# A change to a kernel

A Trainium2 kernel in raw Bass. Each change is traced through the code before it is run; then its result is given, and at the end why.

## The inputs

From the reference program:

~~~python
D_MODEL = 1024
BATCH = 1
SEQ = 256
DEPTH = 1
DEC_BATCH = 8
DEC_SEQ = 1
PAST_LEN = 2048
PAGE_SIZE = 128
MLA_HEADS = 8
Q_LORA = 256
KV_LORA = 128
QK_NOPE = 128
QK_ROPE = 64
V_HEAD = 128
ROPE_THETA = 10000.0
ATTN_SCALE = (QK_NOPE + QK_ROPE) ** -0.5
Q_BLOCK = 128
GLA_HEADS = 4
GLA_DK = 128
GLA_DV = 256
GLA_RANK = 16
GLA_TAU = 16.0
GLA_CHUNK = 64
N_MEM = 256
MEM_HEADS = 4
MEM_HEAD_DIM = 128
N_EXPERTS = 32
TOP_K = 4
D_FF = 1024
SWIGLU_LIMIT = 7.0
SWIGLU_ALPHA = 1.702
EPS = 1e-6
MLA_V_WIDTH = MLA_HEADS * V_HEAD
GLA_K_WIDTH = GLA_HEADS * GLA_DK
GLA_V_WIDTH = GLA_HEADS * GLA_DV
MEM_WIDTH = MEM_HEADS * MEM_HEAD_DIM
IN_SPLITS = (Q_LORA, KV_LORA, QK_ROPE, GLA_K_WIDTH, GLA_K_WIDTH, GLA_V_WIDTH, GLA_V_WIDTH, GLA_RANK, D_MODEL, D_MODEL)
D_IN = Q_LORA + KV_LORA + QK_ROPE + 2 * GLA_K_WIDTH + 2 * GLA_V_WIDTH + GLA_RANK + 2 * D_MODEL
kernel_name = "hybrid_mla_gla_moe_decode_step"
~~~

The reference program's inputs, by name, type and shape:

~~~text
x_prompt: float32 [1, 256, 1024]
x_sample: float32 [8, 1, 1024]
cache_kv_latent: float32 [1, 160, 128, 128]
cache_k_rope: float32 [1, 160, 128, 64]
state_gla: float32 [1, 8, 4, 128, 256]
cache_mem_k: float32 [1, 8, 256, 4, 128]
cache_mem_v: float32 [1, 8, 256, 4, 128]
page_table: int32 [8, 16]
mem_prompt: float32 [1, 256, 1024]
g_attn: float32 [1, 1024]
w_in: float32 [1, 1024, 5584]
g_q: float32 [1, 256]
g_kv: float32 [1, 128]
w_uq: float32 [1, 256, 1536]
w_uk: float32 [1, 128, 8, 128]
w_uv: float32 [1, 128, 8, 128]
w_a2: float32 [1, 16, 512]
b_a: float32 [1, 512]
g_gla: float32 [1, 256]
w_o_mla: float32 [1, 1024, 1024]
w_o_gla: float32 [1, 1024, 1024]
w_out: float32 [1, 1024, 1024]
g_mem: float32 [1, 1024]
w_mk: float32 [1, 1024, 512]
w_mv: float32 [1, 1024, 512]
g_cross: float32 [1, 1024]
w_mq: float32 [1, 1024, 512]
w_mo: float32 [1, 512, 1024]
g_ffn: float32 [1, 1024]
w_router: float32 [1, 1024, 32]
b_router: float32 [1, 32]
w_gate_up: float32 [1, 32, 1024, 2048]
b_gate_up: float32 [1, 32, 2048]
w_down: float32 [1, 32, 1024, 1024]
b_down: float32 [1, 32, 1024]
g_final: float32 [1024]
~~~

## The kernel

This version passes the check below. Parts that the changes do not touch are left out, as marked.

~~~python
from contextlib import ExitStack
import numpy as np
import concourse.bass as bass
from concourse import mybir
ALU = mybir.AluOpType
ACT = mybir.ActivationFunctionType
F32 = mybir.dt.float32
I32 = mybir.dt.int32
U32 = mybir.dt.uint32
AX = mybir.AxisListType.X
P = 128
D = 1024
KC = D // P
PROMPT, SAMPLE = 256, 8
T = PROMPT + SAMPLE
TILES = [(0, 128), (128, 128), (256, 8)]
H_MLA, NOPE, ROPE, LORA = 8, 128, 64, 128
H_GLA, DK, DV, CH = 4, 128, 256, 64
NCH = PROMPT // CH
H_MEM, NMEM = 4, 256
NE, TOPK, DFF = 32, 4, 1024
CAP = 64
SEATS = CAP - SAMPLE
MAX_PASS = -(-PROMPT // SEATS)
PAST, PAGE, NPAGES = 2048, 128, 16
EPS = 1e-6
# ... lines 27 to 34 left out
GAINS = {"g_attn": 0, "g_mem": 8, "g_cross": 16, "g_ffn": 24, "g_final": 32, "g_q": 40, "g_kv": 42, "g_gla": 43, "b_a": 45}
# ... lines 36 to 112 left out
RING_SLOT = [0, 3, 1, 2, 0, 1, 2, 0, 1, 2, 0, 1, 2, 0, 1, 3, 1, 2, 0, 3, 1, 2, 0]
GATE_UP_SLOT = ((3, 4), (1, 5), (2, 0), (6, 7))
DOWN_SLOT = (8, 9)
LAST_DOWN_SLOT = (3, 1, 2, 6)
N_DOWN = NE - 1
# ... lines 118 to 120 left out
def build(nc, ins, outs, consts, gains):
# ... lines 122 to 124 left out
    (y_prompt, y_sample, o_lat_p, o_rope_p, o_state_p, o_memk_p, o_memv_p, o_lat_s, o_rope_s, o_state_s) = outs
    ctx = ExitStack()
    with ctx:
        sems = {}
        def S(name):
            if name not in sems:
                sems[name] = ctx.enter_context(nc.semaphore("s_" + name))
            return sems[name]
        def sb(name, n, dt=F32, p=P):
            return ctx.enter_context(nc.sbuf_tensor(name, [p, n], dt))
        B = [ctx.enter_context(nc.psum_tensor(f"bank{i}", [P, 512], F32)) for i in range(8)]
# ... lines 136 to 145 left out
        whole = sb("npass", 4, I32)
# ... lines 147 to 149 left out
        ident, ones = con("ident"), con("ones")
        def slot(n):
            if n < RING_SLOTS:
                return ring[:, n * SLOT:(n + 1) * SLOT]
            o = {6: MOE_END, 7: 0, 8: MOE_END + SLOT, 9: MOE_END + 2 * SLOT}[n]
            return A[:, o:o + SLOT]
# ... lines 156 to 162 left out
        h_T = resid[:].rearrange("p (c t) -> p c t", t=T)
# ... lines 164 to 177 left out
        rstd = small(T, T)
# ... lines 179 to 217 left out
        def wide_past_queries(a):
            rows = slice(32 * a, 32 * a + 32)
            bank = lin_bank("qb")[rows, :]
# ... lines 221 to 233 left out
        def w_ready(eng, name):
            n = RI[name]
            eng.wait_ge(S(f"slot{RING_SLOT[n]}_loaded"), 16 * (len(before_in_slot(n)) + 1))
# ... lines 237 to 263 left out
        def state_out(eng, i):
            eng.wait_ge(S(f"state_out{i}"), 16 * len(range(i, SAMPLE, NST)))
# ... lines 266 to 313 left out
        hT = moe_buf(512, P)
        sel = moe_buf(3 * 2 * CAP, 2 * CAP)
        wsel = moe_buf(3 * 2 * CAP, 2 * CAP)
        last_hT = xg[:, 0:4, :]
        pick_b = moe_buf(2 * CAP, CAP)
        curp, curw, cureye = moe_buf(12, 4), moe_buf(6, 2), moe_buf(4)
        wselT = moe_buf(T)
        mo_[0] = 10496
        y_rows = moe_buf(1024)
        b_gu = moe_buf(DFF // 2)
        eyes = moe_buf(36)
# ... lines 325 to 332 left out
        take = take_wide[:, NE:4 * NE].rearrange("p (t e) -> p t e", e=NE)
        logits, unpicked = (v.rearrange("p (t e) -> p t e", e=PADS + NE) for v in (up[:, 0:108], gate[:, 0:108]))
        weights = gate[:, 108:204].rearrange("p (t e) -> p t e", e=NE)
        top8 = up[:, 108:132].rearrange("p (t k) -> p t k", k=8)
# ... lines 337 to 343 stand in the diff
        def hn_part(i):
            tt, g = ROWS[i]
            n = TILES[tt][1]
# ... lines 347 to 351 left out
        def _(sp):
            def into(n, nk, cols):
                return slot(n)[:, 0:nk * cols].rearrange("p (c n) -> p c n", c=nk)
# ... lines 355 to 359 left out
            for half in range(2):
# ... lines 361 to 365 left out
            for n, (name, _) in enumerate(RING):
# ... lines 367 to 371 left out
                if name == "in_a":
                    dst = into(RING_SLOT[n], nk, cols)
                    sp.dma_start(dst[:, 0:KC // 2, :], src[:, 0:KC // 2, :]).then_inc(S("in_a_first_half"), 16)
                    sp.dma_start(dst[:, KC // 2:KC, :], src[:, KC // 2:KC, :]).then_inc(S(f"slot{RING_SLOT[n]}_loaded"), 16)
                else:
                    sp.dma_start(into(RING_SLOT[n], nk, cols), src).then_inc(S(f"slot{RING_SLOT[n]}_loaded"), 16)
# ... lines 378 to 382 left out
            def load_expert(n, rows, used=None):
                if used is not None:
                    sp.wait_ge(S(f"slot{n}_used"), used)
                sp.dma_start(slot(n).rearrange("p (c n) -> p c n", n=rows.shape[-1]), rows).then_inc(S(f"slot{n}_loaded"), 16)
# ... lines 387 to 390 left out
            def down_of(e, h):
                if isinstance(e, int):
                    return w_down[0, e].rearrange("(h p c) n -> p h c n", p=P, h=2)[:, h]
                return w_down[0, bass.ds(e, 1)].rearrange("o (h p c) n -> p (o h) c n", p=P, h=2)[:, h]
# ... lines 395 to 400 left out
            def loads_of_pass(p):
                if isinstance(p, int):
                    for j in range(2):
# ... lines 404 to 406 left out
                        sp.dma_start(first_half, gate_up_of(2, j)[:, 0:1, :]).then_inc(S(f"slot{n}_loaded"), 16)
                        sp.wait_ge(S(f"slot{n}_used"), 1)
                        sp.dma_start(second_half, gate_up_of(2, j)[:, 1:2, :]).then_inc(S(f"slot{n}_loaded"), 16)
# ... lines 410 to 414 left out
                with sp.Fori(1, NE // 4) as q:
                    load_gate_up(2 * q + 2, 0, p * (NE // 2 + 1) + q + 1, 0, 3)
                    load_down(2 * q, p * N_DOWN + 2 * q)
                    load_gate_up(2 * q + 2, 0, p * (NE // 2 + 1) + q + 1, 3, 4)
                    load_gate_up(2 * q + 3, 1, p * (NE // 2) + q + 1, 0, 3)
                    load_down(2 * q + 1, p * N_DOWN + 2 * q + 1)
                    load_gate_up(2 * q + 3, 1, p * (NE // 2) + q + 1, 3, 4)
                with sp.Fori(NE // 4, NE // 2 - 2) as q:
                    load_down(2 * q, p * N_DOWN + 2 * q)
                    load_gate_up(2 * q + 2, 0, p * (NE // 2 + 1) + q + 1)
                    load_down(2 * q + 1, p * N_DOWN + 2 * q + 1)
                    load_gate_up(2 * q + 3, 1, p * (NE // 2) + q + 1)
                q = NE // 2 - 2
                load_down(2 * q, p * N_DOWN + 2 * q)
                load_gate_up(2 * q + 2, 0, p * (NE // 2 + 1) + q + 1)
                load_down(2 * q + 1, p * N_DOWN + 2 * q + 1)
                load_gate_up(2 * q + 3, 1, p * (NE // 2) + q + 1)
# ... lines 432 to 438 stand in the diff
            load_expert(3, gate_up_of(0, 0))
            lin_full(sp, last_reader[1])
            load_expert(1, gate_up_of(0, 1))
# ... lines 442 to 445 left out
            load_expert(DOWN_SLOT[0], down_of(0, 0))
# ... lines 447 to 458 left out
            load_expert(DOWN_SLOT[1], down_of(0, 1))
            loads_of_pass(0)
            sp.wait_ge(S("npass"), 1)
            npass = sp.value_load(whole[0:1, 0:1], min_val=1, max_val=MAX_PASS)
            with sp.If(npass > 1):
                with sp.Fori(1, npass) as p:
                    load_gate_up(0, 0, p * (NE // 2 + 1))
                    load_gate_up(1, 1, p * (NE // 2))
                    load_down(0, p * N_DOWN)
                    loads_of_pass(p)
# ... lines 469 to 481 stand in the diff
                .then_inc(S("pages_loaded"), 16)
            for b in range(8):
                j, g = b % 4, b // 4
# ... lines 485 to 492 left out
            pool.dma_start(b_r[:], b_router.to_broadcast([P, NE])).then_inc(S("small_loaded"), 16)
# ... lines 494 to 534 left out
            def widen_values(b):
                if b >= 4:
                    pool.wait_ge(S("kv_sample"), 2 * (b - 3))
                pool.dma_start(v_wide[b % 4], v_rows[b:b + 1, :].to_broadcast([P, H_GLA * DV])).then_inc(S(f"lat{b % 4}"), 16)
# ... lines 539 to 589 left out
            pool.wait_ge(S("y_rows"), 4)
            pool.dma_start(y_rows[0:32, :], b_down[0]).then_inc(S("biases"), 16)
# ... lines 592 to 597 left out
        def _(pe):
# ... lines 599 to 804 left out
            def pair_scores(k):
# ... lines 806 to 813 left out
                for qb, cols in QUERY_BLOCKS:
                    for odd in range(2):
                        half = slice(ROPE * odd, ROPE * odd + ROPE)
# ... lines 817 to 881 left out
            def chunk_scores(tt):
                pe.wait_ge(S("gla_qk"), 1)
                open_bank(f"A{tt}")
                for h in range(H_GLA):
                    for odd in range(2):
                        t0 = P * tt + CH * odd
# ... lines 888 to 1075 left out
            def turn_row_tile(i):
                tt, g = ROWS[i]
                t0, n = TILES[tt]
# ... lines 1079 to 1084 left out
            for k in range(KC):
                pe.wait_ge(S("gained"), KC + k + 1)
# ... lines 1087 to 1091 left out
            mm.then_inc(S("square_sums"), 1)
# ... lines 1093 to 1104 left out
            nc.tensor.matmul(ranks[:, 0:2 * NE], con("before"), take_wide[:, NE:3 * NE], start=False, stop=False)
            nc.tensor.matmul(ranks[:, 2 * NE:3 * NE], ones, take[:, 0, :], start=False, stop=True).then_inc(S("product_full"), 1)
            lin_done(pe, "lt2")
            def gather(half, first=0, last=4, bank=None):
                bank = B[2 + 3 * half] if bank is None else bank
# ... lines 1110 to 1117 left out
            def gate_up_rows(first, last, e, p, q):
                for k in range(first, last):
                    n = GATE_UP_SLOT[k // 2][e]
                    if k % 2 == 0:
                        pe.wait_ge(S(f"slot{n}_loaded"), 16 * (p * (NE // 2 + 1 - e) + q + 1 + earlier_loads(n, p, q)))
# ... lines 1123 to 1126 left out
                    if k % 2:
                        mm.then_inc(S(f"slot{n}_used"), 1)
                    elif k in (0, 2) and e == 0 and isinstance(p, int) and isinstance(q, int) and q == 0:
                        mm.then_inc(S("first_row_used"), 1)
            def bias_rows(e):
                for q in range(4):
                    nc.tensor.matmul(B[q // 2][CAP * (q % 2):CAP * (q % 2) + CAP, :], pick_b[32 * q:32 * q + 32, e, :], b_gu[32 * q:32 * q + 32, :],
                                     start=True, stop=False)
            def turn_hidden(n):
                pe.wait_ge(S("hidden"), n + 1)
                for i in range(4):
                    mm = nc.tensor.transpose(B[3][:, 128 * i:128 * i + 128], up.rearrange("p (a c) -> p c a", c=4)[:, i, :], ident)
                mm.then_inc(S("hidden_turned"), 1)
            def down_product(k, weights, hidden=hT, bank=B[4]):
                for half in range(2):
                    mm = nc.tensor.matmul(bank[CAP * half:CAP * half + CAP, :], hidden[:, k % 4, CAP * (k // 4):CAP * (k // 4) + CAP],
                                          weights[:, 512 * half:512 * half + 512], start=(k == 0), stop=(k == KC - 1))
# ... lines 1144 to 1150 stand in the diff
                for c in range(4):
                    mm = down_product(4 * h + c, slot(j)[:, D * c:D * c + D])
                mm.then_inc(S(f"slot{j}_used"), 1)
            def down_rows(n, p, e):
# ... lines 1155 to 1165 stand in the diff
                pe.wait_ge(S("weights_copied"), m + 1)
                for c in range(first, last):
                    if c >= 3:
                        pe.wait_ge(S("added"), 8 * m + c - 2)
                    nc.tensor.matmul(B[5 + c % 3][:, 0:T], y_rows[:, 128 * c:128 * c + 128], wselT, start=True, stop=True)\
                        .then_inc(S("scattered"), 1)
# ... lines 1172 to 1174 left out
            def expert_pair(q, p, first, last=False):
# ... lines 1176 to 1178 left out
                if not (first and isinstance(m, int)):
# ... lines 1180 to 1218 left out
                scatter(m, 3 if at_beginning else 0, 5)
                gate_up_rows(4, KC, 1, p, q)
                scatter(m, 5, KC)
# ... lines 1222 to 1227 left out
            def turn_weights(m):
                pe.wait_ge(S("weighted"), m + 1)
                for tt, (t0, k) in enumerate(TILES):
                    mm = nc.tensor.transpose(B[6][:, t0:t0 + k], wsel[0:k, tt, :], ident[0:k, 0:k])
                mm.then_inc(S("weights_turned"), 1)
            def last_expert(q, p):
# ... lines 1234 to 1242 stand in the diff
                gate_up_rows(4, KC, 1, p, q)
                rows_of_residual(1)
                down_half(0, n, p, 2 * q)
                turn_hidden(n + 1)
# ... lines 1247 to 1253 stand in the diff
            pe.wait_ge(S("bias_picked"), 1)
            bias_rows(0)
            pe.wait_ge(S("rows_copied"), 6)
            for k in range(KC):
                mm = nc.tensor.transpose(B[4][:, 64 + SAMPLE * k:64 + SAMPLE * k + SAMPLE], hn_tok[0:SAMPLE, 2, P * k:P * k + P], ident[0:SAMPLE, 0:SAMPLE])
# ... lines 1259 to 1262 left out
            gather(0, 2, 4, B[6])
            def rows_of_residual(tt):
                t0, n = TILES[tt]
                for c in range(KC):
# ... lines 1267 to 1278 stand in the diff
                    expert_pair(q, p, False)
                expert_pair(NE // 2 - 1, p, False, True)
# ... lines 1281 to 1302 stand in the diff
            order = [0]
            steps = [0]
            def link(ins):
                steps[0] += 1
                ins.then_inc(S("act_step"), 1)
                act.wait_ge(S("act_step"), steps[0])
            def out(name, dst, func=ACT.Copy, m=P, width=T, src=None, **kw):
# ... lines 1310 to 1312 left out
                nc.scalar.activation(dst, lin_bank(name)[0:m, 0:width] if src is None else src, func, **kw).then_inc(S("product_out"), 1)
            def gain(c, n, name):
                act.wait_ge(S("resid_added"), KC * n + c + 1)
                nc.scalar.activation(late_T[:, c, :], h_T[:, c, :], ACT.Copy, scale=gT[:, GAINS[name] + c:GAINS[name] + c + 1]).then_inc(S("gained"), 1)
# ... lines 1317 to 1322 left out
            def root(k, dst):
                act.wait_ge(S("inverse"), k)
                nc.scalar.activation(dst, dst, ACT.Sqrt).then_inc(S("rstd"), 1)
            act.dma_start(gain_rows[0:N_GAINS, :], gains).then_inc(S("gains_loaded"), 16)
            act.dma_start(x_tok[0:SAMPLE, 2, :], x_sample[:, 0, :]).then_inc(S("x_loaded"), 16)
# ... lines 1328 to 1337 left out
            def root_of_rows(k, parts):
                act.wait_ge(S("inverse"), k)
                for cols, n in parts:
                    ins = nc.scalar.activation(row_sums[0:n, cols], row_sums[0:n, cols], ACT.Sqrt)
                ins.then_inc(S("rstd"), 1)
# ... lines 1343 to 1383 left out
            def past_exp(g):
                act.wait_ge(S("past_bias"), g + 1)
                nc.scalar.activation(past[g], PAST_BANK[g][:], ACT.Exp, bias=past_bias[:, g:g + 1], scale=ATTN_SCALE,
                                     accum_out=past_stat[:, 2 * g + 1:2 * g + 2]).then_inc(S("past_exp"), 1)
# ... lines 1388 to 1392 left out
            def early(*numbers):
                for n in numbers:
                    if n < len(EARLY):
                        group, c = EARLY[n][:2], int(EARLY[n][2])
                        dst = {"gv": gvT, "gq": gqT, "gk": gkT}[group]
# ... lines 1398 to 1405 left out
            def decay_step(u):
# ... lines 1407 to 1416 left out
                if u == 7:
                    nc.scalar.activation(ge[:, :, PROMPT:T], gla[:, :, PROMPT:T], ACT.Exp, scale=1.0 / 16).then_inc(S("decays"), 1)
# ... lines 1419 to 1421 left out
                if u == 9:
                    nc.scalar.activation(gb[:, :, 0:PROMPT], gb[:, :, 0:PROMPT], ACT.Exp, scale=-1.0 / 16).then_inc(S("k_factors"), 1)
# ... lines 1424 to 1427 left out
            def unit_exp(h):
                act.wait_ge(S("shifted"), h + 1)
                for qb, cols in QUERY_BLOCKS:
                    u = 2 * h + qb
                    ins = nc.scalar.activation(att[h % 2][:, cols], att[h % 2][:, cols], ACT.Exp, bias=nmx[:, u:u + 1],
                                               accum_out=nmx[:, 16 + u:17 + u])
# ... lines 1434 to 1470 left out
            def outer_products(b):
# ... lines 1472 to 1475 left out
                for half in range(2):
                    if b:
                        act.wait_ge(S("state_half"), 2 * b - 1 + half)
                    for h in (2 * half, 2 * half + 1):
                        ins = nc.scalar.activation(outer[half][:, DV * (h % 2):DV * (h % 2) + DV], v_wide[b % 4][:, DV * h:DV * h + DV], ACT.Copy,
                                                   scale=gkT[:, h, PROMPT + b:PROMPT + b + 1])
# ... lines 1482 to 1484 left out
            def chunk_product(n):
                h, odd = n // 2, n % 2
# ... lines 1487 to 1506 left out
            for n in range(4):
                tt, pair = n // 2, n % 2
                lin_full(act, f"go{n}")
                for j in range(2):
                    i = 2 * n + j
                    nc.scalar.activation(gla_out[:, i, 0:PROMPT], lin_bank(f"go{n}")[:, DV * j:DV * j + DV], ACT.Square,
                                         accum_out=gla_sum[:, i:i + 1]).then_inc(S("gla_squared"), 1)
# ... lines 1514 to 1519 left out
            for c in range(KC):
# ... lines 1521 to 1523 left out
                if c == 3:
                    for h in range(H_GLA):
                        if TI[f"gt{h}"] % 2:
                            act.wait_ge(S("turn_full"), TI[f"gt{h}"] + 1)
                            for j in range(2):
                                ins = nc.scalar.activation(gla_out[:, 2 * h + j, 0:PROMPT], turn_bank(f"gt{h}")[:, DV * j:DV * j + DV], ACT.Copy,
                                                           scale=gT[:, GAINS["g_gla"] + j:GAINS["g_gla"] + j + 1])
# ... lines 1531 to 1535 left out
            for c in range(KC):
# ... lines 1537 to 1539 left out
                if c == 2:
                    act.wait_ge(S("state_read"), 8)
                    nc.scalar.activation(o_smp_junk, SCORE_BANK[:, 0:DV], ACT.Square, accum_out=gla_sum[:, 8:9]).then_inc(S("o_sample_squared"), 1)
                    act.wait_ge(S("gla_inverse"), 2)
                    link(nc.scalar.activation(gla_scale[:, 8:9], gla_scale[:, 8:9], ACT.Sqrt))
                    nc.scalar.activation(o_smp, SCORE_BANK[:, 0:DV], ACT.Copy, scale=gla_scale[:, 8:9]).then_inc(S("o_sample"), 1)
# ... lines 1546 to 1582 left out
            nc.scalar.activation(xs_exp, xs_own, ACT.Exp, bias=xshift[:, 8:9], accum_out=xs_stat[:, 1:2]).then_inc(S("x_exped"), 1)
# ... lines 1584 to 1599 left out
            def row_tile_out(i):
                act.wait_ge(S("rows_turned"), i + 1)
                dst, src = hn_part(i)
                tt = ROWS[i][0]
                nc.scalar.activation(dst, src, ACT.Copy, scale=rstd_tok[0:TILES[tt][1], tt:tt + 1]).then_inc(S("rows_copied"), 1)
# ... lines 1605 to 1609 left out
            act.wait_ge(S("inverse"), 6)
            nc.scalar.activation(rstd_tok[:, 0:2], rstd_tok[:, 0:2], ACT.Sqrt)
            nc.scalar.activation(rstd_tok[0:SAMPLE, 2:3], rstd_tok[0:SAMPLE, 2:3], ACT.Sqrt).then_inc(S("rstd"), 1)
            act.wait_ge(S("rstd"), 6)
# ... lines 1614 to 1619 left out
            def seats_out(half, first, last, bank=None):
                bank = B[2 + 3 * half] if bank is None else bank
                nc.scalar.copy(xg[:, 4 * half + first:4 * half + last, :].rearrange("p k (e c) -> p k e c", e=2)[:, :, :, 0:SEATS],
                               bank[:].rearrange("p (k e c) -> p k e c", k=4, e=2)[:, first:last, :, 0:SEATS]).then_inc(S("x_pair"), 1)
            def gathered(g):
# ... lines 1625 to 1639 left out
                for half in range(2):
                    act.wait_ge(S("gathered"), 2 * g + half + 3)
                    seats_out(half, 0, 4)
            def hidden_out(n, dst=hT):
                act.wait_ge(S("hidden_turned"), n + 1)
                nc.scalar.copy(dst.rearrange("p a b -> p (a b)"), B[3][:]).then_inc(S("hT"), 1)
            def sigmoid(n):
# ... lines 1647 to 1660 stand in the diff
                if not first:
                    hidden_out(n - 1)
                sigmoid(n)
                if not first:
                    down_out(p, 2 * q - 1, 1)
# ... lines 1666 to 1670 left out
                nc.scalar.copy(wselT, B[6][:, 0:T]).then_inc(S("weights_copied"), 1)
                if last:
                    sigmoid(n + 1)
                    hidden_out(n + 1, last_hT)
                down_out(p, 2 * q, 0)
            def experts(p):
                gathered(p * (NE // 2))
                if isinstance(p, int) and TI["cwt"] % 2:
                    turn_out("cwt", [(wselT[0:NE, :], NE, (0, T))])
                expert_pair(0, p, True)
# ... lines 1681 to 1687 stand in the diff
            with act.If(npass > 1):
# ... lines 1689 to 1714 stand in the diff
            V = nc.vector
            steps = [0]
            def link(ins):
                steps[0] += 1
                ins.then_inc(S("dve_step"), 1)
                dve.wait_ge(S("dve_step"), steps[0])
            def turn_out(name, parts):
                assert TI[name] % 2 == 0, name
                dve.wait_ge(S("turn_full"), TI[name] + 1)
                for dst, m, (a, b) in parts:
                    ins = V.tensor_copy(dst, turn_bank(name)[0:m, a:b])
                ins.then_inc(S("turned_by_dve"), 1)
            def square(src, dst):
                V.tensor_tensor(dst, src, src, ALU.mult).then_inc(S("squares"), 1)
            def square_chunk(src, c, width):
                V.tensor_tensor(squares[:, c * width:(c + 1) * width], src, src, ALU.mult).then_inc(S("squares"), 1)
            def scale_by_rms(k, src, dst, gain, nchunk, width, dim, rs, groups=1):
                dve.wait_ge(S("square_sums"), k - 1)
# ... lines 1733 to 1735 left out
                V.reciprocal(rs[:, :, 0:width], rs[:, :, 0:width]).then_inc(S("inverse"), 1)
                dve.wait_ge(S("rstd"), k)
# ... lines 1738 to 1741 left out
            def inverse_of_mean(heads):
                link(V.tensor_scalar(gla_scale[:, heads], gla_sum[:, heads], 1.0 / DV, EPS, ALU.mult, ALU.add))
                V.reciprocal(gla_scale[:, heads], gla_scale[:, heads]).then_inc(S("gla_inverse"), 1)
            def inverse_of_squares(k, dim, rs):
                dve.wait_ge(S("square_sums"), k - 1)
                link(V.tensor_scalar(rs, B[4][:, 0:T], 1.0 / dim, EPS, ALU.mult, ALU.add))
                V.reciprocal(rs, rs).then_inc(S("inverse"), 1)
                dve.wait_ge(S("rstd"), k)
# ... lines 1750 to 1760 left out
            for c in range(KC):
                dve.wait_ge(S("x_gained"), c + 1)
                V.tensor_copy(h_T[:, c, :], X_BANK[c][:, 0:T]).then_inc(S("x_copied"), 1)
            dve.wait_ge(S("pages_loaded"), 144)
            V.tensor_copy(pages[0:16, :], page_numbers[0:16, :].bitcast(I32)).then_inc(S("pages"), 1)
            def inverse_of_rows_at_start(tiles, parts):
# ... lines 1767 to 1772 left out
                ins.then_inc(S("inverse"), 1)
            def input_out(name, dst):
                lin_full(dve, name)
                V.tensor_tensor(dst, lin_bank(name)[:, 0:T], rstd2[:, 0, :], ALU.mult).then_inc(S("product_out"), 1)
# ... lines 1777 to 1782 left out
            dve.wait_ge(S("rstd"), 2)
# ... lines 1784 to 1786 left out
            dve.wait_ge(S("square_sums"), 1)
# ... lines 1788 to 1798 left out
            for i in range(2):
                V.tensor_scalar(idx[:, :, i, :], SCORE_BANK[:, 0:16].rearrange("p (r b) -> p r b", r=2), con("within")[:, i:i + 1], 2.0, ALU.add, ALU.mult).then_inc(S("idx"), 1)
# ... lines 1801 to 1807 left out
            V.tensor_tensor(krT, krT, rotk, ALU.add).then_inc(S("roped"), 1)
# ... lines 1809 to 1827 left out
            V.tensor_tensor(q_pairs, q_pairs, q_turned, ALU.add).then_inc(S("roped"), 1)
# ... lines 1829 to 1833 left out
            for odd in range(2):
                half = slice(64 * odd, 64 * odd + 64)
                V.tensor_tensor(own_rope[half, :, odd:8:2], q_pairs[half, :, PROMPT:T].rearrange("p j b -> p b j"),
                                bc(krT[half, PROMPT:T, None], [64, 8, 4]), ALU.mult).then_inc(S("q_sample"), 1)
# ... lines 1838 to 2147 left out
            def pick_weights():
                dve.wait_ge(S("x_weights"), 1)
                V.tensor_tensor(weighed_pick, eyes[:, 0:32], bc(lin_bank("xpick")[:, 64:65], [P, 32]), ALU.mult).then_inc(S("x_sample"), 1)
# ... lines 2151 to 2179 left out
            dve.wait_ge(S("square_sums"), 5)
# ... lines 2181 to 2183 left out
            V.reciprocal(rstd_tok[0:SAMPLE, 2:3], rstd_tok[0:SAMPLE, 2:3]).then_inc(S("inverse"), 1)
            dve.wait_ge(S("rstd"), 6)
            for tt, (_, n) in enumerate(TILES):
                lin_full(dve, f"lt{tt}")
                V.scalar_tensor_tensor(out=logits[0:n, tt, PADS:], in0=lin_bank(f"lt{tt}")[0:n, 0:NE], scalar=rstd_tok[0:n, tt:tt + 1], in1=b_r[0:n, :],
                                       op0=ALU.mult, op1=ALU.add).then_inc(S("product_out"), 1)
# ... lines 2190 to 2197 left out
            V.memset(wselT, 0.0).then_inc(S("weights_copied"), 1)
# ... lines 2199 to 2206 left out
            def pick_bias(eye):
                V.tensor_copy(pick_b, bc(eye.rearrange("p (e o) -> p e o", o=1), [P, 2, CAP])).then_inc(S("bias_picked"), 1)
# ... lines 2209 to 2230 left out
            V.tensor_copy(whole[0:1, 0:1], cnts[0:1, 31 + MAX_PASS:32 + MAX_PASS]).then_inc(S("npass"), 1)
            def add_scattered(m, first, last):
                for c in range(first, last):
                    dve.wait_ge(S("scattered"), 8 * m + c + 1)
                    V.tensor_tensor(h_T[:, c, :], h_T[:, c, :], B[5 + c % 3][:, 0:T], ALU.add).then_inc(S("added"), 1)
            def hidden(n, p, q, odd):
                dve.wait_ge(S(f"slot{GATE_UP_SLOT[3][odd]}_used"), p * (NE // 2 + 1 - odd) + q + 1)
# ... lines 2238 to 2241 left out
                V.scalar_tensor_tensor(out=up, in0=up, scalar=1.0, in1=gate, op0=ALU.add, op1=ALU.mult).then_inc(S("gated_up"), 1)
# ... lines 2243 to 2245 left out
            def expert_pair(q, p, first, last=False):
# ... lines 2247 to 2252 left out
                V.tensor_copy(cureye, eyes[:, bass.ds(2 * q, 4)]).then_inc(S("pair_columns"), 1)
# ... lines 2254 to 2263 left out
                pick_bias(cureye[:, 2:4])
            def experts(p):
                expert_pair(0, p, True)
                with dve.Fori(1, NE // 2 - 1) as q:
# ... lines 2268 to 2274 stand in the diff
            with dve.If(npass > 1):
                with dve.Fori(1, npass) as p:
                    V.tensor_scalar(posm, posm, float(-SEATS), None, ALU.add).then_inc(S("next_ranks"), 1)
                    dve.wait_ge(S("next_ranks"), p)
                    dve.wait_ge(S("gathered"), p * NE + 2)
# ... lines 2280 to 2307 stand in the diff
_OUTS = [(1, 256, 1024), (8, 1, 1024), (1, 1, 256, 128), (1, 1, 256, 64), (1, 1, 4, 128, 256), (1, 1, 256, 4, 128), (1, 1, 256, 4, 128),
         (1, 8, 1, 128), (1, 8, 1, 64), (1, 8, 4, 128, 256)]
def kernel(**inputs):
# ... lines 2311 to 2313 left out
    arrays, ins = {}, []
# ... lines 2315 to 2320 left out
    gains = nc.dram_tensor("in_gains", rows.shape, F32, kind="ExternalInput").ap()
# ... lines 2322 to 2328 left out
~~~

## The check

Each version is built for the chip and then run in the instruction-level simulator with its race detector on. The run must end, and the outputs must be finite and agree with the reference within bounds. A version can fail by a data race, a semaphore race, a deadlock, NaN or inf, wrong values, a read of memory that it has not written, or a refusal by the build. The simulator fills memory that was never written with NaN and refuses most reads of bytes that still belong to an earlier tile. The race detector takes semaphore waits and drains, with what follows from them, as order. Queue order serves between TensorE's matmuls and transposes, except in the row-tile case below; on another engine it does not order a compute instruction's write after an earlier compute instruction's read, whatever the distance. It also counts as data races, when nothing orders them, two engines on one PSUM bank and 32-partition quadrant, reads included; two matmuls from different row tiles of one tiling mode into one bank and quadrant; and two Pool instructions in which different Q7 cores both read or both write the same 16 partitions, the cores being counted from each operand's start partition. A wait on an engine's compute instruction covers its earlier compute instructions. Most reads of SBUF or PSUM bytes last written under another tensor's name are refused, padding included.

## Change 1, to the kernel above

~~~diff
--- before.py
+++ after.py
@@ -337,7 +337,9 @@
         top_sum = up[:, 132:138]
         y_tok = view(4160, 3072, D)
         g_rows, y_junk, y_mean = slot(8)[:, 0:D], slot(9)[:, 0:3072].rearrange("p (i n) -> p i n", n=512), slot(8)[:, D:D + 16]
-        Y_BANK = [[B[0], B[1]], [B[2], B[5]], [B[6], B[7]]]
+        g_quads, y_quads = slot(8)[:, 2 * D:2 * D + 256], slot(8)[:, 2 * D + 256:2 * D + 512]
+        Y_BANK = [[B[0], B[1]], [B[2], B[5]]]
+        SAMPLE_BANK, SAMPLE_SUM = B[6], B[7]
         ROWS = [(tt, g) for g in range(2) for tt in range(3)]
         def row_bank(i):
             return B[5 + i % 3]
@@ -432,7 +434,7 @@
                 load_down(NE - 2, p * N_DOWN + NE - 2)
                 for i, n in enumerate(LAST_DOWN_SLOT):
                     sp.wait_ge(S(f"slot{n}_used"), p * (NE // 2 + 1) + NE // 2)
-                    sp.dma_start(slot(n)[:, 0:2 * D].rearrange("p (c n) -> p c n", n=D), down_of(NE - 1, i // 2)[:, 2 * (i % 2):2 * (i % 2) + 2, :])\
+                    sp.dma_start(slot(n)[:, 0:2 * D].rearrange("p (c n) -> p c n", n=512), down_of(NE - 1, i % 2)[:, :, 512 * (i // 2):512 * (i // 2) + 512])\
                         .then_inc(S(f"slot{n}_loaded"), 16)
             last_reader = {RING_SLOT[n]: reader for n, (_, reader) in enumerate(RING)}
             lin_full(sp, last_reader[3])
@@ -469,13 +471,15 @@
             sp.wait_ge(S(f"slot{DOWN_SLOT[0]}_used"), npass * N_DOWN)
             r = GAINS["g_final"]
             sp.dma_start(g_rows, gains[r:r + KC, :].rearrange("(o c) p -> o (c p)", o=1).to_broadcast([P, D])).then_inc(S("g_rows"), 16)
-            for tt, (t0, n) in enumerate(TILES):
-                dst = y_prompt[0, t0:t0 + n, :] if tt < 2 else y_sample[:, 0, :]
-                sp.wait_ge(S("y_rows_out"), tt + 1)
-                if tt == 2:
-                    sp.wait_ge(S("rstd"), 10)
-                sp.dma_start(dst, y_tok[0:n, tt, :]).then_inc(S("y_stored"), 16)
-            sp.wait_ge(S("y_stored"), 48)
+            for j in range(4):
+                sp.dma_start(g_quads[32 * j:32 * j + 32, :], gains[r + 2 * j:r + 2 * j + 2, :].rearrange("(o c) p -> o (c p)", o=1).to_broadcast([32, 256]))\
+                    .then_inc(S("g_rows"), 16)
+            sp.wait_ge(S("y_rows_out"), 1)
+            for j in range(4):
+                sp.dma_start(y_sample[:, 0, 256 * j:256 * j + 256], y_quads[32 * j + 32 - SAMPLE:32 * j + 32, :]).then_inc(S("y_stored"), 16)
+            sp.wait_ge(S("y_rows_out"), 2)
+            sp.dma_start(y_prompt[0, 0:P, :], y_tok[:, 0, :]).then_inc(S("y_stored"), 16)
+            sp.wait_ge(S("y_stored"), 16 * 7)
         @block.gpsimd
         def _(pool):
             pool.dma_start(page_numbers[0:16, 0:8].bitcast(I32), page_table.rearrange("b j -> j b"), allow_slow_non_contiguous=True)\
@@ -1144,7 +1148,7 @@
                 return mm
             def down_half(h, n, p, e):
                 if h == 0:
-                    pe.wait_ge(S("hT"), n + 1)
+                    pe.wait_ge(S("hT"), n + 1 + p)
                     pe.wait_ge(S("y_rows"), 2 * n + 4)
                 j = DOWN_SLOT[h]
                 pe.wait_ge(S(f"slot{j}_loaded"), 16 * (p * N_DOWN + e + 1))
@@ -1155,11 +1159,21 @@
                 down_half(0, n, p, e)
                 down_half(1, n, p, e)
             def last_down_rows(n, p):
-                pe.wait_ge(S("hT"), n + 1)
+                pe.wait_ge(S("hT"), n + 1 + p)
                 for i, j in enumerate(LAST_DOWN_SLOT):
+                    if i == 2:
+                        pe.wait_ge(S("y_rows"), 2 * n + 4)
+                    if i == 3:
+                        pe.wait_ge(S("hT"), n + 2 + p)
+                        add_sample_rows(0)
+                        add_prompt_rows(1, 0)
                     pe.wait_ge(S(f"slot{j}_loaded"), 16 * ((p + 1) * (NE // 2 + 1) + earlier_loads(j, p, NE // 2 - 1)))
-                    for c in range(2):
-                        mm = down_product(2 * i + c, slot(j)[:, D * c:D * c + D], last_hT, B[3])
+                    for c in range(4):
+                        k = 4 * (i % 2) + c
+                        for half in range(2):
+                            a = 512 * c + 256 * half
+                            mm = nc.tensor.matmul(B[3 + i // 2][CAP * half:CAP * half + CAP, 0:256],
+                                                  last_hT[:, k % 4, CAP * (k // 4):CAP * (k // 4) + CAP], slot(j)[:, a:a + 256], start=(k == 0), stop=(k == KC - 1))
                     mm.then_inc(S(f"slot{j}_used"), 1)
             def scatter(m, first, last):
                 pe.wait_ge(S("y_rows"), 4 * m + 4)
@@ -1234,9 +1248,9 @@
                 m = p * (NE // 2) + q
                 n = 2 * m
                 turn_hidden(n)
-                scatter(m, 0, KC)
                 banks_clipped(n + 1)
                 bias_rows(1)
+                scatter(m, 0, KC)
                 gate_up_rows(0, 4, 1, p, q)
                 pe.wait_ge(S("added"), 8 * m + 8)
                 turn_weights(m)
@@ -1247,7 +1261,7 @@
                 banks_clipped(n + 2)
                 rows_of_residual(0)
                 pe.wait_ge(S("weights_copied"), m + 2)
-                rows_of_residual(2)
+                samples_of_residual()
                 down_half(1, n, p, 2 * q)
                 last_down_rows(n + 1, p)
             pe.wait_ge(S("biases"), 80)
@@ -1267,12 +1281,28 @@
                     a = P * (c % 4)
                     nc.tensor.matmul(Y_BANK[tt][c // 4][0:n, a:a + P], h_T[:, c, t0:t0 + n], ident, start=(c % 4 == 0), stop=False,
                                      is_transpose=True)
-            def add_to_rows(done):
-                for tt, (t0, n) in enumerate(TILES):
-                    for g in range(2):
-                        mm = nc.tensor.matmul(Y_BANK[tt][g][0:n, :], wselT[:, t0:t0 + n], y_rows[:, 512 * g:512 * g + 512], start=False, stop=True)
-                        if done:
-                            mm.then_inc(S(done), 1)
+            def samples_of_residual():
+                for c in (0, 2, 4, 6, 1, 3, 5, 7):
+                    j, a = c // 2, P * (c % 2)
+                    nc.tensor.matmul(SAMPLE_BANK[32 * j:32 * j + 32, a:a + P], h_T[:, c, T - 32:T], ident, start=(c % 2 == 0), stop=False)
+            def add_prompt_rows(tt, g):
+                return nc.tensor.matmul(Y_BANK[tt][g][:, :], wselT[:, P * tt:P * tt + P], y_rows[:, 512 * g:512 * g + 512], start=False, stop=True)
+            def add_sample_rows(g):
+                for j in (2 * g, 2 * g + 1):
+                    mm = nc.tensor.matmul(SAMPLE_BANK[32 * j:32 * j + 32, 0:256], wselT[:, T - 32:T], y_rows[:, 256 * j:256 * j + 256], start=False, stop=True)
+                return mm
+            def add_last_rows(experts_done, signal):
+                mm = add_prompt_rows(0, 0)
+                if signal:
+                    mm.then_inc(S("sum_rows"), 1)
+                pe.wait_ge(S("y_rows"), experts_done)
+                mm = add_sample_rows(1)
+                if signal:
+                    mm.then_inc(S("sum_rows"), 1)
+                for tt in range(2):
+                    mm = add_prompt_rows(tt, 1)
+                    if signal:
+                        mm.then_inc(S("sum_rows"), 1)
             def experts(p):
                 expert_pair(0, p, True)
                 with pe.Fori(1, NE // 2 - 1) as q:
@@ -1281,22 +1311,23 @@
             experts(0)
             npass = pe.value_load(whole[0:1, 0:1], min_val=1, max_val=MAX_PASS)
             with pe.If(npass < 2):
-                pe.wait_ge(S("y_rows"), 2 * NE + 4)
                 pe.wait_ge(S("weights_copied"), NE // 2 + 1)
-                add_to_rows("sum_rows")
+                add_last_rows(2 * NE + 4, True)
             with pe.If(npass > 1):
                 with pe.Fori(1, npass) as p:
-                    pe.wait_ge(S("y_rows"), p * (2 * NE) + 4)
                     pe.wait_ge(S("weights_copied"), p * (NE // 2) + 1)
-                    add_to_rows(None)
+                    add_last_rows(p * (2 * NE) + 4, False)
                     pe.wait_ge(S("selected"), p * (NE // 2) + 1)
                     pe.wait_ge(S("x_pair"), p * NE + 2)
                     gather(0)
                     gather(1)
                     experts(p)
-                pe.wait_ge(S("y_rows"), npass * (2 * NE) + 4)
                 pe.wait_ge(S("weights_copied"), npass * (NE // 2) + 1)
-                add_to_rows("sum_rows")
+                add_last_rows(npass * (2 * NE) + 4, True)
+            pe.wait_ge(S("sum_squared"), 2)
+            for j in range(4):
+                mm = nc.tensor.matmul(SAMPLE_SUM[32 * j:32 * j + 32, 0:1], eyes[:, 0:32], y_mean[:, 4:5], start=True, stop=True)
+            mm.then_inc(S("square_sums"), 1)
             assert order == [len(LIN), len(TURN)]
         @block.scalar
         def _(act):
@@ -1647,14 +1678,17 @@
                 act.wait_ge(S("gate"), n + 1)
                 nc.scalar.activation(sg, gate, ACT.Sigmoid, scale=1.702).then_inc(S("sigmoid"), 1)
             def down_out(p, e, odd):
-                if isinstance(e, int) and e >= N_DOWN:
-                    act.wait_ge(S(f"slot{LAST_DOWN_SLOT[-1]}_used"), (p + 1) * (NE // 2 + 1))
-                else:
-                    act.wait_ge(S(f"slot{DOWN_SLOT[1]}_used"), p * N_DOWN + e + 1)
-                bank = B[3] if isinstance(e, int) and e == NE - 1 else B[4]
-                for half in range(1 if isinstance(e, int) and e == NE - 1 else 2):
-                    nc.scalar.copy(y_rows[CAP * odd:CAP * odd + CAP, 512 * half:512 * half + 512], bank[CAP * half:CAP * half + CAP, :])\
+                act.wait_ge(S(f"slot{DOWN_SLOT[1]}_used"), p * N_DOWN + e + 1)
+                for half in range(2):
+                    nc.scalar.copy(y_rows[CAP * odd:CAP * odd + CAP, 512 * half:512 * half + 512], B[4][CAP * half:CAP * half + CAP, :])\
                         .then_inc(S("y_rows"), 1)
+            def last_down_out(p):
+                act.wait_ge(S(f"slot{LAST_DOWN_SLOT[1]}_used"), (p + 1) * (NE // 2 + 1))
+                for half in range(2):
+                    ins = nc.scalar.copy(y_rows[CAP:2 * CAP, 256 * half:256 * half + 256], B[3][CAP * half:CAP * half + CAP, 0:256])
+                ins.then_inc(S("hT"), 1)
+                act.wait_ge(S(f"slot{LAST_DOWN_SLOT[3]}_used"), (p + 1) * (NE // 2 + 1))
+                nc.scalar.copy(y_rows[CAP:2 * CAP, 512:768], B[4][0:CAP, 0:256]).then_inc(S("y_rows"), 1)
             def expert_pair(q, p, first, last=False):
                 m = p * (NE // 2) + q
                 n = 2 * m
@@ -1681,7 +1715,7 @@
                 with act.Fori(1, NE // 2 - 1) as q:
                     expert_pair(q, p, False)
                 expert_pair(NE // 2 - 1, p, False, True)
-                down_out(p, NE - 1, 1)
+                last_down_out(p)
             experts(0)
             act.wait_ge(S("npass"), 1)
             npass = act.value_load(whole[0:1, 0:1], min_val=1, max_val=MAX_PASS)
@@ -1689,26 +1723,31 @@
                 with act.Fori(1, npass) as p:
                     experts(p)
             nc.scalar.activation(y_mean[:, 15:16], rstd_tok[:, 0:1], ACT.Sqrt)
-            def squares_of_rows(tt, g):
-                i, n = 2 * tt + g, TILES[tt][1]
-                act.wait_ge(S("sum_rows"), i + 1)
-                nc.scalar.activation(y_junk[0:n, i, :], Y_BANK[tt][g][0:n, :], ACT.Square, scale=float(D ** -0.5),
-                                     accum_out=y_mean[0:n, i:i + 1]).then_inc(S("sum_squared"), 1)
-            def root_of_rows(tt):
-                n = TILES[tt][1]
-                act.wait_ge(S("inverse"), 7 + tt)
-                nc.scalar.activation(y_mean[0:n, 6 + tt:7 + tt], y_mean[0:n, 6 + tt:7 + tt], ACT.Sqrt).then_inc(S("rstd"), 1)
-            squares_of_rows(0, 0)
-            squares_of_rows(0, 1)
-            squares_of_rows(1, 0)
-            root_of_rows(0)
-            squares_of_rows(1, 1)
-            squares_of_rows(2, 0)
-            squares_of_rows(2, 1)
-            root_of_rows(1)
-            root_of_rows(2)
+            def squares_of_rows(tt, g, summed):
+                i = 2 * tt + g
+                act.wait_ge(S("sum_rows"), summed)
+                nc.scalar.activation(y_junk[:, i, :], Y_BANK[tt][g][:], ACT.Square, scale=float(D ** -0.5),
+                                     accum_out=y_mean[:, i:i + 1]).then_inc(S("sum_squared"), 1)
+            def root_of_rows(i, k):
+                act.wait_ge(S("inverse"), k)
+                nc.scalar.activation(y_mean[:, 6 + i:7 + i], y_mean[:, 6 + i:7 + i], ACT.Sqrt).then_inc(S("rstd"), 1)
+            squares_of_rows(1, 0, 1)
+            act.wait_ge(S("sum_rows"), 2)
+            nc.scalar.activation(y_junk[:, 4, 0:256], SAMPLE_BANK[:, 0:256], ACT.Square, scale=float(D ** -0.5), accum_out=y_mean[:, 4:5])\
+                .then_inc(S("sum_squared"), 1)
+            act.wait_ge(S("gained"), 2 * KC + 1)
+            squares_of_rows(0, 0, 1)
+            squares_of_rows(0, 1, 3)
+            root_of_rows(2, 7)
+            squares_of_rows(1, 1, 4)
+            root_of_rows(0, 8)
+            root_of_rows(1, 9)
             act.wait_ge(S("rstd"), 9)
-            nc.scalar.activation(y_tok[0:SAMPLE, 2, 0:512], y_tok[0:SAMPLE, 2, 0:512], ACT.Copy, scale=y_mean[0:SAMPLE, 8:9]).then_inc(S("rstd"), 1)
+            nc.scalar.activation(y_tok[:, 1, 0:512], y_tok[:, 1, 0:512], ACT.Copy, scale=y_mean[:, 7:8]).then_inc(S("rstd"), 1)
+            act.wait_ge(S("rstd"), 10)
+            act.dma_start(y_prompt[0, P:2 * P, 0:512], y_tok[:, 1, 0:512]).then_inc(S("y_stored"), 16)
+            act.wait_ge(S("y_rows_out"), 3)
+            act.dma_start(y_prompt[0, P:2 * P, 512:1024], y_tok[:, 1, 512:1024]).then_inc(S("y_stored"), 16)
             assert order[0] == len(LIN)
         @block.vector
         def _(dve):
@@ -2268,7 +2307,7 @@
                     expert_pair(q, p, False)
                 expert_pair(NE // 2 - 1, p, False, True)
                 dve.wait_ge(S(f"slot{LAST_DOWN_SLOT[-1]}_used"), (p + 1) * (NE // 2 + 1))
-                V.tensor_copy(y_rows[CAP:2 * CAP, 512:1024], B[3][CAP:2 * CAP, :]).then_inc(S("y_rows"), 1)
+                V.tensor_copy(y_rows[CAP:2 * CAP, 768:1024], B[4][CAP:2 * CAP, 0:256]).then_inc(S("y_rows"), 1)
             experts(0)
             dve.wait_ge(S("npass"), 1)
             npass = dve.value_load(whole[0:1, 0:1], min_val=1, max_val=MAX_PASS)
@@ -2280,28 +2319,34 @@
                     one_hots(posm[:, :, 0:2])
                     pick_bias(eyes[:, 0:2])
                     experts(p)
-            def inverse_of_rows(tt, n):
-                dve.wait_ge(S("sum_squared"), 2 * tt + 2)
-                m = y_mean[0:n, 6 + tt:7 + tt]
-                link(V.scalar_tensor_tensor(out=m, in0=y_mean[0:n, 2 * tt:2 * tt + 1], scalar=EPS, in1=y_mean[0:n, 2 * tt + 1:2 * tt + 2],
-                                            op0=ALU.add, op1=ALU.add))
+            def gained_rows(tt, g, summed):
+                dve.wait_ge(S("sum_rows"), summed)
+                a = slice(512 * g, 512 * g + 512)
+                return V.tensor_tensor(y_tok[:, tt, a], Y_BANK[tt][g][:], g_rows[:, a], ALU.mult)
+            def inverse_of_rows(tt, squared):
+                dve.wait_ge(S("sum_squared"), squared)
+                m = y_mean[:, 6 + tt:7 + tt]
+                link(V.scalar_tensor_tensor(out=m, in0=y_mean[:, 2 * tt:2 * tt + 1], scalar=EPS, in1=y_mean[:, 2 * tt + 1:2 * tt + 2], op0=ALU.add, op1=ALU.add))
                 V.reciprocal(m, m).then_inc(S("inverse"), 1)
-            def rows_of_result(tt, n, halves):
-                dve.wait_ge(S("rstd"), 7 + tt)
-                for g in halves:
-                    a = slice(512 * g, 512 * g + 512)
-                    ins = V.scalar_tensor_tensor(out=y_tok[0:n, tt, a], in0=Y_BANK[tt][g][0:n, :], scalar=y_mean[0:n, 6 + tt:7 + tt],
-                                                 in1=g_rows[0:n, a], op0=ALU.mult, op1=ALU.mult)
-                ins.then_inc(S("y_rows_out"), 1)
-            dve.wait_ge(S("g_rows"), 16)
-            inverse_of_rows(0, P)
-            rows_of_result(0, P, (0, 1))
-            inverse_of_rows(1, P)
-            dve.wait_ge(S("sum_squared"), 5)
-            V.tensor_tensor(y_tok[0:SAMPLE, 2, 0:512], Y_BANK[2][0][0:SAMPLE, :], g_rows[0:SAMPLE, 0:512], ALU.mult)
-            inverse_of_rows(2, SAMPLE)
-            rows_of_result(1, P, (0, 1))
-            rows_of_result(2, SAMPLE, (1,))
+            dve.wait_ge(S("g_rows"), 80)
+            gained_rows(0, 0, 1).then_inc(S("gained"), 1)
+            dve.wait_ge(S("sum_squared"), 1)
+            gained_rows(1, 0, 1)
+            dve.wait_ge(S("square_sums"), 6)
+            link(V.tensor_scalar(y_mean[:, 8:9], SAMPLE_SUM[:, 0:1], EPS, None, ALU.add))
+            V.reciprocal(y_mean[:, 8:9], y_mean[:, 8:9]).then_inc(S("inverse"), 1)
+            inverse_of_rows(0, 4)
+            gained_rows(0, 1, 3).then_inc(S("gained"), 1)
+            dve.wait_ge(S("rstd"), 7)
+            V.scalar_tensor_tensor(out=y_quads, in0=SAMPLE_BANK[:, 0:256], scalar=y_mean[:, 8:9], in1=g_quads, op0=ALU.mult, op1=ALU.mult)\
+                .then_inc(S("y_rows_out"), 1)
+            inverse_of_rows(1, 5)
+            dve.wait_ge(S("rstd"), 8)
+            dve.wait_ge(S("gained"), 2 * KC + 2)
+            V.tensor_scalar(y_tok[:, 0, :], y_tok[:, 0, :], y_mean[:, 6:7], None, ALU.mult).then_inc(S("y_rows_out"), 1)
+            dve.wait_ge(S("rstd"), 9)
+            V.scalar_tensor_tensor(out=y_tok[:, 1, 512:1024], in0=Y_BANK[1][1][:], scalar=y_mean[:, 7:8], in1=g_rows[:, 512:1024],
+                                   op0=ALU.mult, op1=ALU.mult).then_inc(S("y_rows_out"), 1)
 _INS = ["x_prompt", "x_sample", "cache_kv_latent", "cache_k_rope", "state_gla", "cache_mem_k", "cache_mem_v", "page_table", "mem_prompt",
         "g_attn", "w_in", "g_q", "g_kv", "w_uq", "w_uk", "w_uv", "w_a2", "b_a", "g_gla", "w_o_mla", "w_o_gla", "w_out", "g_mem", "w_mk",
         "w_mv", "g_cross", "w_mq", "w_mo", "g_ffn", "w_router", "b_router", "w_gate_up", "b_gate_up", "w_down", "b_down", "g_final"]
~~~

### Trace

1. Hunks in order.
 - Views: `g_quads`, `y_quads` in slot 8 (columns 2048 to 2559). `Y_BANK` loses its third pair; `SAMPLE_BANK` = B[6], `SAMPLE_SUM` = B[7].
 - SP: the last expert's down loads become `n=512` column halves, h = i % 2.
 - SP tail: five `g_rows` DMAs and new stores under `y_stored`, 7 in all.
 - PE `down_half`/`last_down_rows`: `hT` thresholds gain `+ p`; B[3] and B[4] both used; early row additions at i = 3.
 - PE `last_expert`: `scatter` moves behind `bias_rows(1)`; `samples_of_residual` enters.
 - PE tail: `add_last_rows`, `sum_rows` 1 to 4, then a sum matmul into B[7] raising `square_sums`.
 - ACT: `last_down_out` (one extra `hT` per pass), new squares and roots, two DMAs.
 - DVE: `y_rows` copy from B[4]; new tail with `gained`, `inverse`, `y_rows_out`.

2. Down loads. `down_of(31, h)` is [p, 4, 1024] and the slice is [p, 4, 512], against a destination of 2048 columns viewed as 4 x 512. PE reads `a = 512 * c + 256 * half`, with k = 4*(i%2)+c. For i = 0, k = 0..3; i = 1, k = 4..7, closing B[3]. i = 2, 3 do the same for B[4]. B[3] rows 0:64 hold columns 0:256 and rows 64:128 hold 256:512; B[4] holds 512:768 and 768:1024. The copies use exactly these ranges. `start` at k = 0 clears quadrants 0,1 for one half and 2,3 for the other, so neither half clears the other's bits.

3. Are B[3] and B[4] free when written? B[3] was last read by `hidden_out(n + 1, last_hT)`, covered by `hT` ≥ n+1+p: 32 when p = 0. B[4] was last read by expert 30's `down_out`. At i = 2 the wait is `2 * n + 4` with n = 31, that is 66 = 4 + 2*31. It cannot be met by expert 31, whose `y_rows` increments follow slots used later by PE. This closes.

4. Does the extra `hT` upset counts? Pass 0 gives 32 + 1 = 33, and i = 3 waits `n + 2 + p` = 33. In pass 1, expert n = 32 needs n+1+p = 34 = 33 + 1. For the middle trip n = 16, p = 0 it is 17, as before. ACT runs `hidden_out(31)`, `down_out(p, 30, 0)`, `last_down_out`, so 33 means the B[3] copy has finished. No other printed wait names `hT`; omitted lines cannot be judged.

5. Deadlock at i = 3? ACT's copy waits `slot1_used` ≥ 17. Slot 1 serves 16 even experts, plus the increment at i = 1, which PE issues before blocking. It proceeds. Slot 6 likewise reaches 17 after i = 3. SP's loads wait for 16 uses, already reached. `y_rows` ends at 66 + 1 (ACT) + 1 (DVE) = 68 = `2 * NE + 4`.

6. Early additions read `y_rows[:, 0:512]`. Rows 0:64 come from expert 30 (`y_rows` 66, waited at i = 2); rows 64:128 from the copy behind `hT` 33. `add_prompt_rows(0, 0)` before the 68 wait also touches columns 0:512 only. `add_sample_rows(1)` and the g = 1 halves read 512:1024, after 68. `wselT` is guarded by `weights_copied` m+2 = 17.

7. Moved scatter. `turn_hidden(n)` waits `hidden`, which the DVE produces from the clipped gate and up values, so `banks_clipped(n + 1)` should add no circular wait; its body is left out. `scatter` writes B[5] to B[7], `bias_rows(1)` B[0] and B[1]. The `added` wait of 8m+8 still precedes `turn_weights` and the residual rows. Expert 30's overwrite of `y_rows` waits `slot9_used`, later than the scatter in PE order.

8. Sample bank. B[6] held turned weights; ACT's copy is waited before `samples_of_residual`. Output [32, 128] for quadrant j from `h_T[:, c, 232:264]`: rows 24..31 are tokens 256..263. c = 0 starts quadrant 0, clearing its bits over the bank; c = 1 meets clear bits in columns 128:256 and overwrites, as the Trainium skill's PSUM page states. Later additions accumulate over 0:256. All contract over 128 rows, so no differing row tiles meet. Stores take rows 32j+24 to 32j+32, columns 256j: correct.

9. Sample sum. `eyes[:, 0:32]` is used in printed code (`pick_bias`, `bias_rows` by 32-row groups) as an identity repeated per quadrant, so the matmul adds the four partial means and spreads the sum to each quadrant. PE waits `sum_squared` 2, the sample square. `square_sums` rises from 5 to 6; the DVE waits 6, then adds EPS and inverts (`inverse` 7), ACT roots it (`rstd` 7).

10. Bank conflicts in the tail. ACT squares B[2] while DVE reads B[0]; DVE reads B[2] only after `sum_squared` 1. ACT reads B[0] only after `gained` 17. B[1]: ACT squares it (`sum_squared` 4), DVE reads it after `inverse_of_rows(0, 4)`. B[6]: DVE reads after `rstd` 7. B[5]: DVE reads after `rstd` 9. `sum_rows` 3 and 4 order PE's writes of B[1] and B[5]. The B[4] copies by ACT and DVE use quadrants 0,1 and 2,3. Clean.

11. Could the tail cycle? DVE: `sum_rows` 1, `gained` 17, `sum_squared` 1, `square_sums` 6. ACT meanwhile squares (1,0), the sample, waits 17, squares (0,0), (0,1), then `inverse` 7. PE needs only `sum_squared` 2. DVE then gets `sum_squared` 4, gives `inverse` 8, `gained` 18; ACT gives `rstd` 7, squares (1,1), roots 8; DVE gives `inverse` 9. No cycle. `gained` 16 beforehand is consistent with PE's `KC + k + 1`; the calls of `gain` are not all printed.

12. Stores and hazards. ACT scales `y_tok[:, 1, 0:512]`, written by DVE before `inverse` 9, which ACT waited for; then it waits `rstd` 10 before its DMA. DVE's in-place multiply waits its own `gained` 18. `y_stored` totals 4 + 1 + 2 = 7, waited as 112. `g_rows` 5*16 = 80 is waited whole. Slot 8 and 9 reads on PE precede these writes.

13. `y_tok[:, 1, 0:512]` (view columns 5184 to 5695) is now written while PE may still read `wselT`. Whether they overlap depends on the layout in left-out lines. The printed `mo_[0] = 10496` follows `wselT` and puts `y_rows` well beyond `y_tok`'s end, 7232, but does not place `wselT` itself. Reads of `last_hT` are over by `sum_rows` 1.

14. Weighing: no fault is met in the printed lines. The riskiest new access is the early read of `y_rows[:, 0:512]` at i = 3, closed by `pe.wait_ge(S("hT"), n + 2 + p)` with the `2 * n + 4` wait. The residue is the unseen layout of step 13. The forecast is a pass.

Verdict before the run: it passes the check (chance of passing: 82 in 100).

### Result

The version passed the check. It also gave the right result on a Trainium2 chip.

## Why change 1 passed

A near version failed with a data race:

~~~text
PsumBankConflict: PSUM bank conflict (core 0): PE WRITE(bank3) and the earlier Activation READ(bank3) both use PSUM bank 3, partitions 0-31, and nothing orders them: the earlier instruction is Activation instruction #495 and engine PE is only synchronized with Activation instructions through #492.
Prior Instruction I-5122 : ACT TensorCopy wait:S[s_slot1_used]>=17 out=[dt.float32@arena_set+1651456:[[25640, 64], [1, 256]]] in=[dt.float32@bank3_set:[[512, 64], [1, 256]]] 
[cut]
~~~

From that version to this one (the hunks that bear on the fault; 2 others are left out):

~~~diff
--- before.py
+++ after.py
@@ -1162,4 +1162,6 @@
                 pe.wait_ge(S("hT"), n + 1 + p)
                 for i, j in enumerate(LAST_DOWN_SLOT):
+                    if i == 2:
+                        pe.wait_ge(S("y_rows"), 2 * n + 4)
                     if i == 3:
                         pe.wait_ge(S("hT"), n + 2 + p)
@@ -1171,5 +1173,5 @@
                         for half in range(2):
                             a = 512 * c + 256 * half
-                            mm = nc.tensor.matmul(B[3][CAP * half:CAP * half + CAP, 256 * (i // 2):256 * (i // 2) + 256],
+                            mm = nc.tensor.matmul(B[3 + i // 2][CAP * half:CAP * half + CAP, 0:256],
                                                   last_hT[:, k % 4, CAP * (k // 4):CAP * (k // 4) + CAP], slot(j)[:, a:a + 256], start=(k == 0), stop=(k == KC - 1))
                     mm.then_inc(S(f"slot{j}_used"), 1)
@@ -1687,5 +1689,5 @@
                 ins.then_inc(S("hT"), 1)
                 act.wait_ge(S(f"slot{LAST_DOWN_SLOT[3]}_used"), (p + 1) * (NE // 2 + 1))
-                nc.scalar.copy(y_rows[CAP:2 * CAP, 512:768], B[3][0:CAP, 256:512]).then_inc(S("y_rows"), 1)
+                nc.scalar.copy(y_rows[CAP:2 * CAP, 512:768], B[4][0:CAP, 0:256]).then_inc(S("y_rows"), 1)
             def expert_pair(q, p, first, last=False):
                 m = p * (NE // 2) + q
@@ -2305,5 +2308,5 @@
                 expert_pair(NE // 2 - 1, p, False, True)
                 dve.wait_ge(S(f"slot{LAST_DOWN_SLOT[-1]}_used"), (p + 1) * (NE // 2 + 1))
-                V.tensor_copy(y_rows[CAP:2 * CAP, 768:1024], B[3][CAP:2 * CAP, 256:512]).then_inc(S("y_rows"), 1)
+                V.tensor_copy(y_rows[CAP:2 * CAP, 768:1024], B[4][CAP:2 * CAP, 0:256]).then_inc(S("y_rows"), 1)
             experts(0)
             dve.wait_ge(S("npass"), 1)
~~~

The weak place is PE filling the second pair of column blocks while ACT drains the first. `last_down_out` copies `B[3]` as soon as `slot1_used` reaches 17, which PE signals at the end of i = 1. PE's wait `pe.wait_ge(S("hT"), n + 2 + p)` stands only at i = 3, so nothing orders the i = 2 matmuls after that copy.

The near version sent i = 2 to `B[3]` columns 256:512. Its message names an ACT copy with `wait:S[s_slot1_used]>=17`, 64 partitions by 256 columns of bank 3, against a PE write to bank 3, partitions 0-31. The PE instruction is likely an i = 2, half = 0 matmul. Disjoint columns did not help: the rule, stated by the check and by the Trainium skill on PSUM, goes by bank and quadrant.

Here `B[3 + i // 2]` puts i = 2 and 3 in `B[4]`, and both later copies follow. `B[4]` was last read by expert 30's `down_out`. The added `pe.wait_ge(S("y_rows"), 2 * n + 4)`, 66 in pass 0, orders that read before the overwrite.

In this version's tail `gained` 17 also orders ACT's read of `B[0]` after the DVE's read of it; the near version's tail is not printed.

The trace in hindsight. The forecast was right. Step 3 decided it with the 66 wait that frees `B[4]`, helped by step 2's bank split. The recounts agree: `hT` 32, 33 and 34, `y_rows` 66 and 68, `slot1_used` 17, `gained` 18, `y_stored` 112. The gap is that no step asks what ACT reads during i = 2. Step 5 has the copy released by i = 1, but the danger of keeping `B[3]` for i = 2 is not drawn. Step 10 does close the `B[0]` pair. Steps 4, 7, 11 and 13 rested partly on left-out lines. The pass settles for the checker the layout doubt about `wselT` and `y_tok` and the unseen `banks_clipped` and `gain` calls.

To carry over. When a product's evacuation is started early so that TensorE can go on, check that the matmuls issued before the evacuation's completion wait use another PSUM bank or other quadrants, not merely other columns. Then check that the new bank's previous reader is waited for.
